# A change to a kernel

A Trainium2 kernel in raw Bass. Each change is traced through the code before it is run; then its result is given, and at the end why.

## The inputs

From the reference program:

~~~python
D_MODEL = 1024
BATCH = 1
SEQ = 2048
DEPTH = 2
N_META = 16
N_MIXERS = 2
N_CONV_LAYERS = (DEPTH + 1) // 2
N_GLA_LAYERS = DEPTH // 2
DN_ALPHA = (2 * DEPTH) ** 0.25
DN_BETA = (8 * DEPTH) ** -0.25
LN_EPS = 1e-5
RMS_EPS = 1e-6
CONV_CH = D_MODEL
CONV_TAPS = 31
CONV_IN = 3 * CONV_CH
GLA_HEADS = 4
GLA_DK = D_MODEL // 2
GLA_DV = D_MODEL
GLA_HK = GLA_DK // GLA_HEADS
GLA_HV = GLA_DV // GLA_HEADS
GLA_GATE_RANK = 16
GLA_TAU = 16.0
GLA_CHUNK = 64
GLA_IN = 2 * GLA_DK + 2 * GLA_DV + GLA_GATE_RANK
DEPTH_2 = 1
D_MIX = D_MODEL
D_ATTN = D_MIX // 2
D_POOL = D_MIX - D_ATTN
HEAD_DIM = 64
N_Q_HEADS = D_ATTN // HEAD_DIM
N_KV_HEADS = 2
Q_PER_KV = N_Q_HEADS // N_KV_HEADS
D_KV = N_KV_HEADS * HEAD_DIM
WINDOW = 128
BLOCK = 128
N_BUCKETS = 32
MAX_DISTANCE = 128
POOL_WINDOWS = (2, 4, 8, 16)
N_POOL_GROUPS = len(POOL_WINDOWS)
POOL_GROUP = D_POOL // N_POOL_GROUPS
D_IN = 2 * D_ATTN + 2 * D_KV + 2 * D_POOL
EPS = 1e-6
NEG = -1e30
_drawn_inputs = setup_inputs
def setup_inputs(seed=0):
    out = dict(first_inputs(seed))
    for name, value in second_inputs(seed + 1).items():
        if name != "x":
            out[name + "_2"] = value
    return out
def setup_inputs(seed=0):
    import zlib
    import numpy as np
    out = dict(_drawn_inputs(seed))
    spreads = {}
    factors = {'conv_b_in': 8.0,
     'conv_b_dw': 8.0,
     'conv_norm_g': 8.0,
     'conv_norm_b': 8.0,
     'conv_b_out': 2.975,
     'gla_b_a': 8.0,
     'gla_norm_g': 8.0,
     'attn_sink_2': 8.0}
    for name, (base, spread) in spreads.items():
        noise = np.random.default_rng([zlib.crc32(name.encode()), seed]).standard_normal(out[name].shape)
        drawn = base * np.exp(spread * noise) if base else spread * noise
        out[name] = __import__('jax').numpy.asarray(drawn.astype(out[name].dtype))
    for name, factor in factors.items():
        out[name] = (out[name] * factor).astype(out[name].dtype)
    return out
~~~

## The kernel

This version passes the check below. Parts that the changes do not touch are left out, as marked.

~~~python
from contextlib import ExitStack
import numpy as np
import concourse.bass as bass
from concourse import mybir
F32 = mybir.dt.float32
F16 = mybir.dt.float16
ACT = mybir.ActivationFunctionType
ALU = mybir.AluOpType
P = 128
D = 1024
KT = D // P
SEQ = 2048
META = 16
# ... lines 14 to 20 left out
WS = 256.0
# ... lines 22 to 24 left out
PRM_TAP, PRM_BDW, PRM_BA, PRM_BG, PRM_BZ, PRM_NG, PRM_NB = 0, 31, 32, 33, 34, 35, 36
NPRM = 37
# ... lines 27 to 34 left out
    def sb(self, name, shape, dt=F32):
        return self.ctx.enter_context(self.nc.sbuf_tensor(f"{self.stage}_{name}", shape, dt))
    def ps(self, name, shape, dt=F32):
        return self.ctx.enter_context(self.nc.psum_tensor(f"{self.stage}_{name}", shape, dt))
    def sem(self, name):
        self.sems.append(self.nc.alloc_semaphore(name=f"{self.stage}_{name}"))
        return self.sems[-1]
class Ahead:
    def __init__(self, nc):
        self.nc, self.sem, self.count = nc, nc.alloc_semaphore(name="loaded_ahead"), 0
# ... lines 45 to 56 left out
def three_pass(nc, out, w_hi, w_lo, x_hi, x_lo, first, last):
    nc.tensor.matmul(out, w_hi, x_hi, start=first, stop=False)
    nc.tensor.matmul(out, w_hi, x_lo, start=False, stop=False)
    return nc.tensor.matmul(out, w_lo, x_hi, start=False, stop=last)
# ... lines 61 to 78 left out
GROUP = 4 * P
# ... lines 80 to 112 left out
def conv_layer(nc, ahead, out_w, next_loads, xT, conv_w, conv_prm, gate_z, rows_in, vecs, rows_out, C, H_hi, H_lo):
    g_dram, b_dram, bias_dram = vecs
    with ExitStack() as ctx:
        m = Mem(nc, ctx, "cv")
        G, A, Z = 0, 1, 2
# ... lines 118 to 122 left out
        R, R0 = 3, 5
# ... lines 124 to 162 left out
        eps = rest[:, used + 34:used + 36]
# ... lines 164 to 324 left out
        with nc.Block() as block:
# ... lines 326 to 440 left out
            def _(act):
# ... lines 442 to 456 left out
                def gate(j, t):
# ... lines 458 to 461 left out
                    nc.scalar.activation(sig[:, i % 2, 0:w], bank(j, t, G), ACT.Tanh, scale=0.5 / WS,
                                         bias=col(j, PRM_BG)).then_inc(s_tanh, 1)
                    act.wait_ge(s_tanh, i + 1)
                    nc.scalar.activation(sig[:, i % 2, 0:w], sig[:, i % 2, 0:w], ACT.Copy, scale=0.5, bias=0.5).then_inc(s_sig, 1)
                def silu_z(j, t):
# ... lines 467 to 470 left out
                    nc.scalar.activation(zs[:, (n - 1) % 2, 0:TW[t]], bank(j, t, Z), ACT.Silu, scale=1.0 / WS,
                                         bias=col(j, PRM_BZ)).then_inc(s_sz, 1)
                def start_sum(U):
# ... lines 474 to 476 left out
                    nc.scalar.activation(acc_unit(U), window(U, TAPS - 1), ACT.Identity, scale=col(U // 2, TAPS - 1),
                                         bias=col(U // 2, PRM_BDW)).then_inc(s_init, 1)
# ... lines 479 to 539 left out
                def silu(T, k):
# ... lines 541 to 549 left out
                    nc.scalar.activation(silu_at(T, k), c_tile(T, k), ACT.Silu, scale=col(k, PRM_NG),
                                         bias=col(k, PRM_NB)).then_inc(c_sl, 1)
# ... lines 552 to 564 left out
                pv = prm[:, :].rearrange("p (j n) -> p j n", n=NPRM)
# ... lines 566 to 672 left out
                for s in range(NS + 2):
# ... lines 674 to 685 left out
                    if s < NS:
# ... lines 687 to 690 left out
                        nc.scalar.activation(tile(s), tile(s), ACT.Identity, scale=sd[0:n, b, 1:2],
                                             bias=sd[0:n, b, 2:3]).then_inc(s_u, 1)
# ... lines 693 to 698 left out
            def _(pool):
# ... lines 700 to 786 left out
                nc.gpsimd.affine_select(out=ident, in_=ident, compare_op=ALU.not_equal, fill=1.0, base=0,
                                        pattern=[[-1, P]], channel_multiplier=1).then_inc(s_id, 1)
# ... lines 789 to 895 left out
            def _(dve):
# ... lines 897 to 930 left out
                def first_tokens(q):
# ... lines 932 to 943 left out
                    bias = bass.AP(w.tensor, w.offset + j * NPRM + PRM_BDW, [list(w.ap[0]), [NPRM, 2], [0, META]])
# ... lines 945 to 1063 left out
def gla_out(nc, ahead, next_loads, rows_in, vecs, rows_out, pre_g, gs, bias_in, early_w, front, M, H_hi, H_lo):
    g_dram, b_dram = vecs
    with ExitStack() as ctx:
# ... lines 1067 to 1077 left out
        ident, eps = m.sb("ident", [P, P]), m.sb("eps", [P, 2])
# ... lines 1079 to 1115 left out
        with nc.Block() as block:
            @block.sync
            def _(sp):
# ... lines 1119 to 1127 left out
                for buf, v in ((g_bc, g_dram), (b_bc, b_dram), (pg_bc, pre_g)):
                    sp.dma_start(buf[:, :], bass.AP(v.tensor, v.offset, [[0, P], [1, D]])).then_inc(s_vec, 16)
# ... lines 1130 to 1152 left out
            def _(pool):
                nc.gpsimd.memset(ident[:, :], 0.0).then_inc(s_id, 1)
                pool.wait_ge(s_id, 1)
                nc.gpsimd.affine_select(out=ident[:, :], in_=ident[:, :], compare_op=ALU.not_equal, fill=1.0, base=0,
                                        pattern=[[-1, P]], channel_multiplier=1).then_inc(s_id, 1)
# ... lines 1158 to 1166 left out
            def _(act):
# ... lines 1168 to 1176 left out
                nc.scalar.activation(vec, pt[1][1][0:HEADS, :], ACT.Copy).then_inc(s_bs, 1)
                def first_norm(s):
                    b = s % 2
                    act.wait_ge(s_mv, s + 1)
                    nc.scalar.activation(sd[:, b, 0:1], mv[:, b, 1:2], ACT.Sqrt, bias=eps[:, 0:1]).then_inc(s_sd, 1)
                    act.wait_ge(s_nm, s + 1)
                    nc.scalar.activation(tile(s), tile(s), ACT.Identity, scale=sd[:, b, 1:2], bias=sd[:, b, 2:3]).then_inc(s_u, 1)
                def second_norm(s):
# ... lines 1185 to 1190 left out
                    nc.scalar.activation(s2[:, b, 1:2], s2[:, b, 0:1], ACT.Sqrt, scale=1.0 / D, bias=eps[:, 1:2]).then_inc(s_sd2, 1)
                def high(s):
                    for h in range(2):
                        act.wait_ge(s_tr, 2 * s + h + 1)
                        nc.scalar.activation(columns(H_hi, s, h), turned(s, h), ACT.Copy).then_inc(s_th, 1)
# ... lines 1196 to 1249 left out
            def _(dve):
                for i, e in enumerate((LN_EPS / ALPHA ** 2, RMS_EPS)):
                    nc.vector.memset(eps[:, i:i + 1], e).then_inc(s_eps, 1)
# ... lines 1253 to 1255 left out
                for h in range(2):
                    for k in range(KT):
# ... lines 1258 to 1263 left out
                        nc.vector.scalar_tensor_tensor(out=w_lo[:, k, half(h)], in0=w_in[:, k, half(h)],
                                                       scalar=gs[:, k % 2:k % 2 + 1], in1=w_hi[:, k, half(h)], op0=ALU.mult,
                                                       op1=ALU.subtract).then_inc(s_wl, 1)
# ... lines 1267 to 1292 left out
                def low(s):
                    for h in range(2):
                        dve.wait_ge(s_th, 2 * s + h + 1)
                        nc.vector.tensor_tensor(columns(H_lo, s, h), turned(s, h), columns(H_hi, s, h), ALU.subtract).then_inc(s_tl, 1)
                for s in range(NR + 2):
                    if s == END:
                        dve.wait_ge(s_bo, 16)
                        dve.wait_ge(s_kh, 1)
                        nc.vector.scalar_tensor_tensor(out=wkv[1][:, 0].rearrange("p k n -> p (k n)"), in0=attn_slot(M, 0), scalar=WS,
                                                       in1=wkv[0][:, 0].rearrange("p k n -> p (k n)"), op0=ALU.mult,
                                                       op1=ALU.subtract).then_inc(s_kl, 1)
# ... lines 1304 to 1315 left out
GH = 4
DK = D // 2 // GH
DV = D // GH
TAU = 16.0
BLK = 32
NB = P // BLK
NG = 1 + SEQ // GROUP
NCH = 1 + SEQ // P
# ... lines 1324 to 1326 left out
VSLOTS = 5
# ... lines 1328 to 1339 left out
def gla_first_loads(M, w_heads, w_a):
    src = [w_a[:, h * NPIECE:(h + 1) * NPIECE] for h in range(2)]
    src += [w_heads[0, :, q * NPIECE:(q + 1) * NPIECE] for q in range(PIECES)]
    return [(gla_slot(M, i), x) for i, x in enumerate(src)]
def gla_mix(nc, ahead, next_w, next_gain, w_heads, w_gate, M, H_hi, H_lo):
    with ExitStack() as ctx:
        m = Mem(nc, ctx, "gm")
        wqk = [m.sb("wqk_hi", [P, KT, 2 * DK], F16), m.sb("wqk_lo", [P, KT, 2 * DK], F16)]
        wvr = [m.sb("wvr_hi", [P, KT, 2 * DV], F16), m.sb("wvr_lo", [P, KT, 2 * DV], F16)]
# ... lines 1349 to 1358 left out
        smd = m.sb("block_logs", [P, NSM])
        sme = m.sb("block_decays", [P, 3, NSM])
        q1, k1 = m.sb("q_rel", [P, 2, GROUP]), m.sb("k_rel", [P, 2, GROUP])
        qi, kd = m.sb("q_inter", [P, 2, GROUP]), m.sb("k_state", [P, 2, GROUP])
        first = m.sb("first_group", [P, 4, META])
# ... lines 1364 to 1371 stand in the diff
        ident = m.sb("ident", [P, P])
        cst = m.sb("consts", [P, 3])
        zero, one, eps = cst[:, 0:1], cst[:, 1:2], cst[:, 2:3]
        loaded = ahead.count
        wa = [vr[:, s, :].bitcast(F16).rearrange("p (k n) -> p k n", k=KT) for s in (0, 1)]
        p_q, p_k, p_lg = m.ps("q", [P, 512]), m.ps("k", [P, 512]), m.ps("logit", [P, 512])
        p_vr = [m.ps(f"vr{b}", [P, 512]) for b in range(2)]
        p_at, p_o, p_s = m.ps("att", [P, 512]), m.ps("o", [P, 512]), m.ps("state_part", [P, 512])
        p_kd, p_ot = p_at[:, P:2 * P], p_s[:, DV:2 * DV]
# ... lines 1381 to 1385 left out
        s_c = m.sem("constants")
        s_a1p, s_a1 = m.sem("a1_psum"), m.sem("a1_done")
        s_lg, s_q, s_k = m.sem("logit_psum"), m.sem("q_psum"), m.sem("k_psum")
        s_x, s_ab, s_e, s_ln = m.sem("logit"), m.sem("abs"), m.sem("exp_abs"), m.sem("log1p")
        s_g, s_bm = m.sem("log_sigmoid"), m.sem("decay_rel")
        s_sc, s_sd = m.sem("scan"), m.sem("block_logs")
        s_se, s_eq, s_ek = m.sem("block_decays"), m.sem("exp_q"), m.sem("exp_k")
        s_q1, s_k1 = m.sem("q_rel"), m.sem("k_rel")
        s_kv = m.sem("group_ready")
# ... lines 1395 to 1404 stand in the diff
        Q = lambda hd, G: hd * (NG - 1) + G
        ROW = lambda hd, c: hd * (NCH - 1) + c
# ... lines 1407 to 1412 stand in the diff
            return hd * NCH + 4 * G + 1
        def buf(x, i, G, w):
            return x[:, G % 2, 0:w] if G else first[:, i, 0:w]
        def decays(G):
            return sme[:, G % 2 if G else 2, :]
        def projections_before(R):
            hd, c = R[0], R[2]
            if c in (1, 5, 9):
                return [(hd, (c + 3) // 4 + 1)]
            if c in (12, 13) and hd + 1 < GH:
                return [(hd + 1, c - 12)]
            return []
        def slots():
            for i in range(len(CHUNKS) + LEAD):
                R = CHUNKS[i - LEAD] if i >= LEAD else None
                V = CHUNKS[i] if i < len(CHUNKS) else None
                yield projections_before(R) if R else [(0, i)] if i < 2 else [], R, V
        def next_pieces(R):
            hd, c = R[0], R[2]
            if hd + 1 == GH:
                return ()
            return {9: range(0, 2), 10: range(2, QK_PIECES), 12: range(QK_PIECES, PIECES)}.get(c, ())
        LATE = (GH - 1) * NCH + NCH - 5
        def oT_bank(cc):
            return p_ot if cc < LATE else p_vr[cc % 2][:, 0:2 * P]
# ... lines 1438 to 1450 left out
        def staged(hd, q):
            if hd == 0:
                return gla_slot(M, 2 + q)
            return room(hd, q, q + 1) if hd < GH - 1 or q < WIDE_PIECES else wst[:, q % 2, :]
        with nc.Block() as block:
            @block.sync
            def _(sp):
                sp.dma_start(wg[:, :], w_gate[0]).then_inc(s_wg, 16)
                for hd in range(1, GH):
                    sp.wait_ge(s_wl, 2 + PIECES * hd)
                    for a in range(0, PIECES if hd < GH - 1 else WIDE_PIECES, 4):
                        sp.dma_start(room(hd, a, a + 4), w_heads[hd, :, a * NPIECE:(a + 4) * NPIECE]).then_inc(s_ww[a // 4], 16)
                    if hd == GH - 1:
# ... lines 1464 to 1468 left out
                    if hd == GH - 1:
# ... lines 1470 to 1473 left out
                sp.wait_ge(s_k, GH * NG)
                sp.wait_ge(s_vr, GH * NCH)
                ahead.load(sp, w_out_room(H_hi), w_out_rows(next_w))
            @block.gpsimd
            def _(pool):
                nc.gpsimd.memset(ident[:, :], 0.0).then_inc(s_c, 1)
# ... lines 1480 to 1487 stand in the diff
                                        pattern=[[1, P]], channel_multiplier=-1).then_inc(s_c, 1)
                def group(hd, G):
                    g = hd * NG + G
                    w, nb = (META, 1) if G == 0 else (GROUP, 4 * NB)
                    bl = w // nb
                    blocks = lambda x: x.rearrange("p (i n) -> p i n", n=bl)
# ... lines 1494 to 1496 left out
                    if G:
                        pool.wait_ge(s_q1, Q(hd, G))
                        if free is not None:
                            pool.wait_ge(s_o, ROWS(free))
                        nc.gpsimd.tensor_tensor(blocks(buf(qi, 2, G, w)), blocks(buf(q1, 0, G, w)), spread(e[:, OM:OM + nb], bl),
# ... lines 1502 to 1505 left out
                    nc.gpsimd.tensor_tensor(blocks(buf(kd, 3, G, w)), blocks(buf(k1, 1, G, w)), spread(e[:, OR:OR + nb], bl),
                                            ALU.mult).then_inc(s_kv, 1)
                    if G:
                        b = G % 2
                        if free is not None:
                            pool.wait_ge(s_at, ROWS(free))
                        for I in (1, 2, 3):
                            dec = e[:, OI[I]:OI[I] + 4 * (I + 1)].rearrange("p (c j) -> p c j", j=I + 1)
                            src = k1[:, b, :].rearrange("p (c j n) -> p c j n", c=4, n=BLK)
                            for c in range(4):
# ... lines 1516 to 1522 stand in the diff
            def _(act):
                nc.scalar.preload_act_table_set("natural_log_exp_and_others")
                act.wait_ge(ahead.sem, loaded)
                def split(hd, qs):
                    for q in qs:
                        if not (isinstance(hd, int) and hd == 0):
                            if hd < GH - 1 or q < WIDE_PIECES:
# ... lines 1530 to 1534 left out
                        if q >= QK_PIECES and (v := past(hd * NCH)) is not None:
                            act.wait_ge(s_vr, v)
                        nc.scalar.activation(piece(q)[0], staged(hd, q), ACT.Copy, scale=WS).then_inc(s_wh, 1)
                split(0, range(PIECES))
                act.wait_ge(s_c, NCONST + 2)
                for c in range(NG):
                    act.wait_ge(s_a1p, c + 1)
                    if c == 0:
                        nc.scalar.activation(a1m[:, :], p_lg[0:32, 0:META], ACT.Copy, scale=1.0 / WS).then_inc(s_a1, 1)
                    else:
                        r = slice(32 * (c - 1), 32 * c)
                        nc.scalar.activation(a1[r, :], (p_k, p_q)[c % 2][r, :], ACT.Copy, scale=1.0 / WS).then_inc(s_a1, 1)
                def gate(hd, G):
# ... lines 1548 to 1552 left out
                    if (v := past(Q(hd, max(G - 1, 0)))) is not None:
                        act.wait_ge(s_q1, v)
                    nc.scalar.activation(x, p_lg[:, 0:w], ACT.Identity, bias=wg[:, 4 * P:4 * P + 1]).then_inc(s_x, 1)
# ... lines 1556 to 1560 left out
                    nc.scalar.activation(l, l, ACT.Ln, bias=one).then_inc(s_ln, 1)
                    act.wait_ge(s_bm, g + 1)
                    if G:
                        nc.scalar.activation(l, x, ACT.Exp, scale=1.0 / TAU).then_inc(s_eq, 1)
                        act.wait_ge(s_eq, Q(hd, G))
# ... lines 1566 to 1573 left out
                def evac(hd, c, n):
                    cc = hd * NCH + c
                    pv, s = p_vr[cc % 2], vr[0:n, cc % VSLOTS, :]
                    rs = s[:, DV:2 * DV]
                    act.wait_ge(s_vr, cc + 1)
                    if (v := past(cc + 1 - VSLOTS)) is not None:
# ... lines 1580 to 1586 stand in the diff
                        nc.scalar.activation(rs, rs, ACT.Ln, bias=one[0:n, :]).then_inc(s_rl, 1)
                        act.wait_ge(s_rl, ROW(hd, c))
                        nc.scalar.activation(rs, rs, ACT.Exp, scale=-1.0).then_inc(s_rg, 1)
                def store_hi(hd, c, n):
                    act.wait_ge(s_ot, ROW(hd, c))
                    hi = mixed(hd, c, n)[0]
                    nc.scalar.activation(hi, oT_bank(hd * NCH + c).rearrange("p (j n) -> p j n", j=2)[:, :, 0:n], ACT.Copy).then_inc(s_hi, 1)
                def squares(hd, G, c, off, n):
                    row = ROW(hd, c)
                    act.wait_ge(s_o, row)
                    if row > 1:
                        act.wait_ge(s_og, row - 1)
# ... lines 1599 to 1605 stand in the diff
                    for group in before:
                        gate(*group)
                    if R and i > LEAD:
                        hd, G, c, off, n = CHUNKS[i - LEAD - 1]
                        if c:
                            store_hi(hd, c, n)
                    if V:
                        evac(V[0], V[2], V[4])
                    if R:
                        if R[2]:
                            squares(*R)
                        split(R[0] + 1, next_pieces(R))
                store_hi(GH - 1, NCH - 1, P)
            @block.tensor
            def _(pe):
                def tokens(G, off=0, n=None):
                    c0 = 0 if G == 0 else META + (G - 1) * GROUP + off
                    n = (META if G == 0 else GROUP) if n is None else n
                    return slice(c0, c0 + n), n
                for G in range(NG):
                    tk, n = tokens(G)
                    bank = p_lg if G == 0 else (p_k, p_q)[G % 2]
# ... lines 1628 to 1635 left out
                def project(hd, G):
# ... lines 1637 to 1648 left out
                    both = (p_q, slice(0, DK), s_q1, s_q, past(Q(hd, G - 1))), (p_k, slice(DK, 2 * DK), s_k1, s_k, past(g))
                    for bank, cols, free, done, v in both if G else both[1:]:
                        if v is not None:
                            pe.wait_ge(free, v)
                        for k in range(KT):
                            mm = three_pass(nc, bank[:, 0:n], wqk[0][:, k, cols], wqk[1][:, k, cols], H_hi[:, k, tk],
                                            H_lo[:, k, tk], k == 0, k == KT - 1)
                        mm.then_inc(done, 1)
                def project_vr(hd, G, c, off, n, between=None):
                    tk, _ = tokens(G, off, n)
                    if c == 0:
# ... lines 1660 to 1666 stand in the diff
                    for k in range(KT):
                        if k == KT // 2 and between:
                            between()
                        mm = three_pass(nc, p_vr[cc % 2][0:n, cols], H_hi[:, k, tk], H_lo[:, k, tk], wvr[0][:, k, cols],
                                        wvr[1][:, k, cols], k == 0, k == KT - 1)
                    mm.then_inc(s_vr, 1)
                def scores(hd, G, c, off, n):
                    cc, bl, w = hd * NCH + c, min(n, BLK), META if G == 0 else GROUP
# ... lines 1675 to 1682 stand in the diff
                                              buf(q1, 0, G, w)[:, off + I * bl:off + (I + 1) * bl], start=True, stop=True)
                    if c:
                        mm.then_inc(s_at, 1)
                    nc.tensor.transpose(p_kd[0:n, :], buf(kd, 3, G, w)[:, off:off + n], ident[:, :]).then_inc(s_kt, 1)
                def transpose_o(hd, c, n):
                    cc = hd * NCH + c
# ... lines 1689 to 1695 stand in the diff
                    for j in range(2):
                        mm = nc.tensor.transpose(oT_bank(cc)[:, j * P:j * P + n], og[0:n, j * P:(j + 1) * P], ident[0:n, 0:n])
# ... lines 1698 to 1720 stand in the diff
                    old = None
                    if R:
                        scores(*R)
                        if i > LEAD:
                            hd, G, c, off, n = CHUNKS[i - LEAD - 1]
                            if c:
                                old = lambda: transpose_o(hd, c, n)
                    if V:
                        hd2, G2, c2, off2, n2 = V
                        project_vr(hd2, G2, c2, off2, n2, old)
                    if R:
                        outputs(*R)
                    if old and not V:
                        old()
                transpose_o(GH - 1, NCH - 1, P)
            @block.vector
            def _(dve):
                dve.wait_ge(ahead.sem, loaded)
                for h in range(2):
# ... lines 1740 to 1742 left out
                    nc.vector.scalar_tensor_tensor(out=wa[1][:, 4 * h:4 * h + 4, :].rearrange("p k n -> p (k n)"),
                                                   in0=gla_slot(M, h), scalar=WS,
                                                   in1=wa[0][:, 4 * h:4 * h + 4, :].rearrange("p k n -> p (k n)"),
                                                   op0=ALU.mult, op1=ALU.subtract).then_inc(s_wl, 1)
                def split(hd, qs):
                    for q in qs:
                        hi, lo = piece(q)
                        dve.wait_ge(s_wh, hd * PIECES + q + 1)
                        nc.vector.scalar_tensor_tensor(out=lo, in0=staged(hd, q), scalar=WS, in1=hi, op0=ALU.mult,
                                                       op1=ALU.subtract).then_inc(s_wl, 1)
                split(0, range(PIECES))
                dve.wait_ge(s_c, NCONST + 2)
                def gate(hd, G):
                    g = hd * NG + G
                    w, nb = (META, 1) if G == 0 else (GROUP, 4 * NB)
                    bl = w // nb
# ... lines 1759 to 1761 left out
                    nc.vector.scalar_tensor_tensor(out=x, in0=x, scalar=0.0, in1=l, op0=ALU.min,
                                                   op1=ALU.subtract).then_inc(s_g, 1)
# ... lines 1764 to 1771 left out
                    mid = bb[:, :, bl // 2 - 1:bl // 2]
                    dve.wait_ge(s_sc, hd * NCH + chunks(G)[-1][0] + 1)
                    nc.vector.tensor_tensor(blocks(x), bb, spread(mid.rearrange("p i a -> p (i a)"), bl),
                                            ALU.subtract).then_inc(s_bm, 1)
# ... lines 1776 to 1784 left out
                    nc.vector.tensor_tensor(view(OR, nb).rearrange("p (c j) -> p c j", c=nch), spread(last, bpc), mids,
                                            ALU.subtract).then_inc(s_sd, 1)
                    nc.vector.tensor_copy(view(OL, nch), last).then_inc(s_sd, 1)
                    if G:
                        for I in (1, 2, 3):
# ... lines 1790 to 1796 stand in the diff
                        dve.wait_ge(ready[1], count)
                        if (v := past(chunks_done(*before_it(hd, G)))) is not None:
                            if G:
                                dve.wait_ge(s_at, ROWS(v))
                            dve.wait_ge(s_kv, KV(*before_it(hd, G)))
                        nc.vector.scalar_tensor_tensor(out=out, in0=psum[:, 0:w], scalar=scale, in1=e,
                                                       op0=ALU.mult, op1=ALU.mult).then_inc(done, 1)
                def store_lo(hd, c, n):
                    dve.wait_ge(s_hi, ROW(hd, c))
                    hi, lo = mixed(hd, c, n)
                    nc.vector.tensor_tensor(lo, oT_bank(hd * NCH + c).rearrange("p (j n) -> p j n", j=2)[:, :, 0:n], hi,
                                            ALU.subtract).then_inc(s_lo, 1)
                def rows(hd, G, c, off, n):
                    cc, bl = hd * NCH + c, min(n, BLK)
                    if c:
                        dve.wait_ge(s_at, ROW(hd, c))
# ... lines 1813 to 1829 stand in the diff
                    dve.wait_ge(s_ds, cc + 1)
                    if (v := past(ROW(hd, c))) is not None:
                        dve.wait_ge(s_o, v)
                    if c == 0:
                        nc.vector.tensor_copy(S[:, :], p_s[:, 0:DV]).then_inc(s_S, 1)
                        return
                    e = OL + (c - 1) % 4
                    dve.wait_ge(s_S, cc)
                    nc.vector.scalar_tensor_tensor(out=S[:, :], in0=S[:, :], scalar=decays(G)[:, e:e + 1],
                                                   in1=p_s[:, 0:DV], op0=ALU.mult, op1=ALU.add).then_inc(s_S, 1)
                    dve.wait_ge(s_rst, ROW(hd, c))
                    dve.wait_ge(s_rs, ROW(hd, c))
                    nc.vector.scalar_tensor_tensor(out=og[0:n, :], in0=p_o[0:n, 0:DV], scalar=ss[0:n, 2:3],
                                                   in1=vr[0:n, cc % VSLOTS, DV:2 * DV], op0=ALU.mult,
                                                   op1=ALU.mult).then_inc(s_og, 1)
                for i, (before, R, V) in enumerate(slots()):
                    for group in before:
                        gate(*group)
                    if R:
                        rows(*R)
                        if i > LEAD:
# ... lines 1851 to 1856 stand in the diff
                        state(*R)
                        split(R[0] + 1, next_pieces(R))
                store_lo(GH - 1, NCH - 1, P)
HD = 64
QT = D // 2 // P
BAND = 3 * P
NBLK = SEQ // P
HEADS = 2 * QT
# ... lines 1865 to 1879 left out
def attn_first_loads(M, w_kv, w_tiles):
    half = [slice(h * (WCOLS // 2), (h + 1) * (WCOLS // 2)) for h in range(2)]
    return [(attn_slot(M, 2 * i + h), w[:, half[h]]) for i, w in enumerate((w_kv, w_tiles[0])) for h in range(2)]
# ... lines 1883 to 1886 left out
def attn_mix(nc, ahead, next_w, w_tiles, sink, copies, early_w, front, M, H_hi, H_lo):
    with ExitStack() as ctx:
# ... lines 1889 to 1894 left out
        bias = m.sb("bias", [P, HEADS, BAND + 1])
# ... lines 1896 to 1898 left out
        sb = m.sb("probs", [P, 3, 2, BAND + 1])
# ... lines 1900 to 1908 left out
        p_q, p_g = front[:, 0, :], front[:, 1, :]
        p_s, p_t = m.ps("p_scores", [P, 2, 512]), m.ps("p_probsT", [P, 2, 512])
# ... lines 1911 to 1913 left out
        s_in, s_c = m.sem("small_loaded"), m.sem("constants")
# ... lines 1915 to 1918 left out
        s_vh, s_vl = m.sem("v_hi_done"), m.sem("v_lo_done")
        s_q, s_g, s_qe, s_ql = m.sem("q_psum"), m.sem("gate_psum"), m.sem("qT_hi_done"), m.sem("qT_lo_done")
# ... lines 1921 to 1926 left out
        NCONST = 3
# ... lines 1928 to 1941 left out
        with nc.Block() as block:
            @block.sync
            def _(sp):
                skew = bass.AP(copies.tensor, copies.offset + P - 1, [[PITCH - 1, P], [(P + 1) * PITCH, HEADS], [1, BAND]])
                sp.dma_start(bias[:, :, 0:BAND], skew).then_inc(s_bias, 16)
# ... lines 1947 to 1958 left out
            def _(pool):
                nc.gpsimd.memset(ident[:, :], 0.0).then_inc(s_c, 1)
                nc.gpsimd.memset(one[:, :], 1.0).then_inc(s_c, 1)
                pool.wait_ge(s_c, 2)
                nc.gpsimd.affine_select(out=ident[:, :], in_=ident[:, :], compare_op=ALU.not_equal, fill=1.0, base=0,
                                        pattern=[[-1, P]], channel_multiplier=1).then_inc(s_c, 1)
# ... lines 1965 to 1969 left out
                def store_lo(g):
                    hi, lo = mixed(g)
                    pool.wait_ge(s_hi, g + 1)
                    nc.gpsimd.tensor_tensor(lo, og[:, :], hi, ALU.subtract).then_inc(s_lo, 1)
# ... lines 1974 to 1979 left out
            def _(act):
                nc.scalar.preload_act_table_set("natural_log_exp_and_others")
                def split(i, h, buf):
# ... lines 1983 to 1986 left out
                    nc.scalar.activation(set_piece(buf, h), staged(i, h), ACT.Copy, scale=WS).then_inc(s_wh, 1)
                split(0, 1, wkv[0])
                for T in range(NBLK // 4):
                    if T >= 2:
                        act.wait_ge(s_kp, T - 1)
                    nc.scalar.activation(kT[0][:, T * GROUP:(T + 1) * GROUP], k_bank(T), ACT.Copy, scale=1.0 / WS).then_inc(s_kh, 1)
                    if T < 2:
                        split(1, T, w[0])
                for T in range(NBLK // 4):
                    act.wait_ge(s_vp, T + 1)
                    nc.scalar.activation(v_block(0, T), p_t[:, T % 2, :], ACT.Copy, scale=1.0 / WS).then_inc(s_vh, 1)
                act.wait_ge(s_c, NCONST)
                def q_evac(g):
                    act.wait_ge(s_q, g + 1)
                    if g >= 2:
                        act.wait_ge(s_s, 4 * (g - 1))
                    nc.scalar.activation(qT[0][:, g % 2, :], p_q, ACT.Copy, scale=HD ** -0.5).then_inc(s_qe, 1)
                def gate(g):
# ... lines 2005 to 2010 left out
                    nc.scalar.activation(sg[:, par, :], sg[:, par, :], ACT.Ln, bias=one[:, :]).then_inc(s_gl, 1)
# ... lines 2012 to 2014 left out
                def evac_probs(U):
# ... lines 2016 to 2019 left out
                    for h in range(2):
                        nc.scalar.activation(pts[0][:, U % 2, h, 0:nk * P], p_t[:, h, 0:nk * P], ACT.Copy, scale=WS).then_inc(s_pe, 1)
                def exps(U):
                    r, wd = U % 3, band(U % NBLK)[1] * P + 1
                    act.wait_ge(s_nm, U + 1)
                    for h in range(2):
                        nc.scalar.activation(sb[:, r, h, 0:wd], sb[:, r, h, 0:wd], ACT.Exp, scale=-1.0,
                                             bias=nm[:, r, h:h + 1], accum_out=sm[:, r, h:h + 1]).then_inc(s_ex, 1)
                def store_hi(g):
                    act.wait_ge(s_og, g + 1)
                    nc.scalar.activation(mixed(g)[0], og[:, :], ACT.Copy).then_inc(s_hi, 1)
                for U in range(NU + 4):
# ... lines 2032 to 2034 left out
                    if U < NU:
                        exps(U)
                        last = p == QT - 1
                        if n == 10 and not last:
                            act.wait_ge(s_q, g + 2)
# ... lines 2040 to 2047 left out
                        if U in (NU - 12, NU - 10):
# ... lines 2049 to 2051 left out
                            nc.scalar.activation(pool_piece(wu[0], h), attn_slot(M, 4 + h), ACT.Copy, scale=WS).then_inc(s_uh, 1)
# ... lines 2053 to 2056 left out
            def _(pe):
# ... lines 2058 to 2064 left out
                for T in range(NBLK // 4):
                    if T >= 2:
                        pe.wait_ge(s_vl, T - 1)
# ... lines 2068 to 2087 left out
                pe.wait_ge(s_c, NCONST)
                pe.wait_ge(s_vl, NBLK // 4)
# ... lines 2090 to 2137 left out
                for U in range(NU + 3):
                    parts = [(), ()]
                    if U < NU:
# ... lines 2141 to 2147 left out
                        parts = [ks[:len(ks) // 2], ks[len(ks) // 2:]]
# ... lines 2149 to 2278 left out
def pool_final(nc, ahead, w_pool_in, pool_w, pool_scale, edges, w_out, post_g, rows_in, rows_out, early_w, front, M, H_hi, H_lo):
    G = len(WINDOWS)
# ... lines 2281 to 2283 left out
    with ExitStack() as ctx:
# ... lines 2285 to 2295 left out
        ss = m.sb("stats", [P, 2, 4])
        eps = m.sb("eps", [P, 1])
# ... lines 2298 to 2308 left out
        s_in, s_c, s_ps = m.sem("small_loaded"), m.sem("constants"), m.sem("scale_done")
# ... lines 2310 to 2620 left out
def program(nc, xT, x_rows, conv_w, conv_prm, conv_w_out, conv_b_out, ln_g, ln_b, gla_w, gla_w_a, gla_w_gate,
# ... lines 2622 to 2627 left out
    with ExitStack() as ctx:
# ... lines 2629 to 2637 left out
        front = ctx.enter_context(nc.psum_tensor("front", [P, 2, 512], F32))
# ... lines 2639 to 2699 left out
~~~

## The check

Each version is built for the chip and then run in the instruction-level simulator with its race detector on. The run must end, and the outputs must be finite and agree with the reference within bounds. A version can fail by a data race, a semaphore race, a deadlock, NaN or inf, wrong values, a read of memory that it has not written, or a refusal by the build. The simulator fills memory that was never written with NaN and refuses most reads of bytes that still belong to an earlier tile.

## Change 1, to the kernel above

~~~diff
--- before.py
+++ after.py
@@ -1364,8 +1364,8 @@
         kv = [None] + [m.sb(f"k_block{I}", [P, 2, 4, (I + 1) * BLK]) for I in (1, 2, 3)]
         vr = m.sb("v_r", [P, VSLOTS, 2 * DV])
         S = m.sb("state", [P, DV])
-        att = m.sb("attT", [P, P])
-        kdn = m.sb("k_state_rows", [P, P])
+        att = [m.sb("attT_hi", [P, P], F16), m.sb("attT_lo", [P, P], F16)]
+        kdn = [m.sb("k_rows_hi", [P, P], F16), m.sb("k_rows_lo", [P, P], F16)]
         og = m.sb("gated", [P, DV])
         ss = m.sb("o_stats", [P, 3])
         mask = m.sb("mask", [P, P])
@@ -1395,10 +1395,11 @@
         s_vr, s_v, s_re, s_rl, s_rg, s_rs = (m.sem("vr_psum"), m.sem("v_done"), m.sem("r_exp"), m.sem("r_log"),
                                              m.sem("r_sigmoid"), m.sem("r_silu"))
         s_at, s_kt, s_am, s_kdn = m.sem("att_psum"), m.sem("kdT_psum"), m.sem("att_masked"), m.sem("kd_rows")
+        s_vl, s_aml, s_amk, s_kdl = m.sem("v_lo_done"), m.sem("att_lo"), m.sem("att_lo_masked"), m.sem("kd_rows_lo")
         s_o, s_ds, s_S = m.sem("o_psum"), m.sem("dS_psum"), m.sem("state_done")
         s_sq, s_l2, s_rst, s_og = m.sem("o_squares"), m.sem("o_log"), m.sem("o_rstd"), m.sem("gated")
         s_ot, s_hi, s_lo = m.sem("oT_psum"), m.sem("mixed_hi"), m.sem("mixed_lo")
-        NCONST = 6
+        NCONST = 7
         SD = lambda hd, G: hd * (2 + 6 * (NG - 1)) + 2 + 6 * G
         KV = lambda hd, G: hd * (1 + 5 * (NG - 1)) + 1 + 5 * G
         AM = lambda hd, c: hd * NB * (NCH - 1) + NB * c
@@ -1407,6 +1408,8 @@
         ROWS = lambda chunks: chunks - (chunks + NCH - 1) // NCH
         LEAD = NCH - 13
         CHUNKS = [(hd, G, c, off, n) for hd in range(GH) for G in range(NG) for c, off, n in chunks(G)]
+        def v_half(h, cc, n):
+            return vr[0:n, cc % VSLOTS, 0:DV].bitcast(F16)[:, h * DV:(h + 1) * DV]
         def before_it(hd, G):
             return (hd - 1, 0) if G == 0 else (hd, G - 2) if G >= 3 else (hd - 1, G + 2)
         def chunks_done(hd, G):
@@ -1480,8 +1483,9 @@
                 nc.gpsimd.memset(mask[:, :], 1.0).then_inc(s_c, 1)
                 for i, v in enumerate((0.0, 1.0, RMS_EPS)):
                     nc.gpsimd.memset(cst[:, i:i + 1], v).then_inc(s_c, 1)
-                nc.gpsimd.memset(att[:, :], 0.0).then_inc(s_c, 1)
-                pool.wait_ge(s_c, 6)
+                for a in att:
+                    nc.gpsimd.memset(a[:, :], 0.0).then_inc(s_c, 1)
+                pool.wait_ge(s_c, 7)
                 nc.gpsimd.affine_select(out=ident[:, :], in_=ident[:, :], compare_op=ALU.not_equal, fill=1.0, base=0,
                                         pattern=[[-1, P]], channel_multiplier=1).then_inc(s_c, 1)
                 nc.gpsimd.affine_select(out=mask[:, :], in_=mask[:, :], compare_op=ALU.is_ge, fill=0.0, base=0,
@@ -1516,7 +1520,13 @@
                                 i = nc.gpsimd.tensor_tensor(kv[I][:, b, c, :].rearrange("p (j n) -> p j n", n=BLK),
                                                             src[:, c, 0:I + 1, :], spread(dec[:, c, :], BLK), ALU.mult)
                             i.then_inc(s_kv, 1)
+                def masked_lo(hd, c):
+                    pool.wait_ge(s_aml, AM(hd, c))
+                    nc.gpsimd.affine_select(out=att[1][:, :], in_=att[1][:, :], compare_op=ALU.is_ge, fill=0.0, base=0,
+                                            pattern=[[1, P]], channel_multiplier=-1).then_inc(s_amk, 1)
                 for before, R, V in slots():
+                    if R and R[2]:
+                        masked_lo(R[0], R[2])
                     for hd, G in before:
                         group(hd, G)
             @block.scalar
@@ -1580,7 +1590,7 @@
                         act.wait_ge(s_ds, v)
                         if ROWS(v):
                             act.wait_ge(s_og, ROWS(v))
-                    nc.scalar.activation(s[:, 0:DV], pv[0:n, 0:DV], ACT.Copy, scale=1.0 / WS).then_inc(s_v, 1)
+                    nc.scalar.activation(v_half(0, cc, n), pv[0:n, 0:DV], ACT.Copy, scale=1.0 / WS).then_inc(s_v, 1)
                     if c:
                         nc.scalar.activation(rs, pv[0:n, DV:2 * DV], ACT.Exp, scale=-1.0 / WS).then_inc(s_re, 1)
                         act.wait_ge(s_re, ROW(hd, c))
@@ -1599,7 +1609,7 @@
                         act.wait_ge(s_ot, row - 1)
                     nc.scalar.activation(og[0:n, :], p_o[0:n, 0:DV], ACT.Square, accum_out=ss[0:n, 0:1]).then_inc(s_sq, 1)
                     act.wait_ge(s_sq, row)
-                    nc.scalar.activation(ss[0:n, 1:2], ss[0:n, 0:1], ACT.Ln, scale=1.0 / DV, bias=eps[0:n, :]).then_inc(s_l2, 1)
+                    nc.scalar.activation(ss[0:n, 1:2], ss[0:n, 0:1], ACT.Ln, scale=1.0 / (DV * WS * WS), bias=eps[0:n, :]).then_inc(s_l2, 1)
                     act.wait_ge(s_l2, row)
                     nc.scalar.activation(ss[0:n, 2:3], ss[0:n, 1:2], ACT.Exp, scale=-0.5).then_inc(s_rst, 1)
                 for i, (before, R, V) in enumerate(slots()):
@@ -1660,7 +1670,7 @@
                         pe.wait_ge(s_wl, 2 + (hd + 1) * PIECES)
                     cc = hd * NCH + c
                     if (v := past(cc - 1)) is not None:
-                        pe.wait_ge(s_v, v)
+                        pe.wait_ge(s_vl, v)
                         if ROWS(v):
                             pe.wait_ge(s_rs, ROWS(v))
                     cols = slice(0, 2 * DV if c else DV)
@@ -1675,8 +1685,8 @@
                     pe.wait_ge(s_kv, KV(hd, G))
                     if cc:
                         if AM(hd, max(c - 1, 0)):
-                            pe.wait_ge(s_am, AM(hd, max(c - 1, 0)))
-                        pe.wait_ge(s_kdn, cc)
+                            pe.wait_ge(s_aml, AM(hd, max(c - 1, 0)))
+                        pe.wait_ge(s_kdl, cc)
                     for I in range(n // bl if c else 0):
                         keys = kv[I][:, G % 2, (c - 1) % 4, :] if I else buf(k1, 1, G, w)[:, off:off + bl]
                         mm = nc.tensor.matmul(p_at[0:(I + 1) * bl, I * bl:(I + 1) * bl], keys,
@@ -1689,7 +1699,7 @@
                     pe.wait_ge(s_og, ROW(hd, c))
                     pe.wait_ge(s_S, cc + 1)
                     if cc == LATE:
-                        pe.wait_ge(s_v, GH * NCH)
+                        pe.wait_ge(s_vl, GH * NCH)
                         pe.wait_ge(s_rs, GH * (NCH - 1))
                     if cc >= LATE + 2:
                         pe.wait_ge(s_lo, ROW(hd, c) - 2)
@@ -1698,23 +1708,23 @@
                     mm.then_inc(s_ot, 1)
                 def outputs(hd, G, c, off, n):
                     cc, w = hd * NCH + c, META if G == 0 else GROUP
-                    v_ = vr[0:n, cc % VSLOTS, 0:DV]
-                    pe.wait_ge(s_v, cc + 1)
+                    v_ = [v_half(h, cc, n) for h in range(2)]
+                    pe.wait_ge(s_vl, cc + 1)
                     if c:
                         pe.wait_ge(s_S, cc)
                         if (v := past(ROW(hd, c) - 1)) is not None:
                             pe.wait_ge(s_og, v)
                             pe.wait_ge(s_sq, v)
                         nc.tensor.matmul(p_o[0:n, 0:DV], buf(qi, 2, G, w)[:, off:off + n], S[:, :], start=True, stop=False)
-                        pe.wait_ge(s_am, AM(hd, c))
-                        nc.tensor.matmul(p_o[:, 0:DV], att[0:n, :], v_, start=False, stop=True).then_inc(s_o, 1)
-                    pe.wait_ge(s_kdn, cc + 1)
+                        pe.wait_ge(s_amk, ROW(hd, c))
+                        three_pass(nc, p_o[:, 0:DV], att[0][0:n, :], att[1][0:n, :], *v_, False, True).then_inc(s_o, 1)
+                    pe.wait_ge(s_kdl, cc + 1)
                     if (v := past(cc)) is not None:
                         pe.wait_ge(s_S, v)
                         if cc <= LATE and ROWS(v):
                             pe.wait_ge(s_lo, ROWS(v))
                             pe.wait_ge(s_hi, ROWS(v))
-                    nc.tensor.matmul(p_s[:, 0:DV], kdn[0:n, :], v_, start=True, stop=True).then_inc(s_ds, 1)
+                    three_pass(nc, p_s[:, 0:DV], kdn[0][0:n, :], kdn[1][0:n, :], *v_, True, True).then_inc(s_ds, 1)
                 for i, (before, R, V) in enumerate(slots()):
                     for group in before:
                         project(*group)
@@ -1790,7 +1800,7 @@
                             mi = mids[:, :, I:I + 1].rearrange("p c a -> p (c a)")
                             nc.vector.tensor_tensor(view(OI[I], 4 * (I + 1)).rearrange("p (c j) -> p c j", c=4),
                                                     spread(mi, I + 1), mids[:, :, 0:I + 1], ALU.subtract).then_inc(s_sd, 1)
-                    both = ((p_q, buf(q1, 0, G, w), l, (s_q, s_eq), Q(hd, G), DK ** -0.5 / WS, s_q1),
+                    both = ((p_q, buf(q1, 0, G, w), l, (s_q, s_eq), Q(hd, G), DK ** -0.5, s_q1),
                             (p_k, buf(k1, 1, G, w), x, (s_k, s_ek), g + 1, 1.0 / WS, s_k1))
                     for psum, out, e, ready, count, scale, done in both if G else both[1:]:
                         dve.wait_ge(ready[0], count)
@@ -1813,17 +1823,27 @@
                     dve.wait_ge(s_kt, cc + 1)
                     if c and (v := past(ROW(hd, c) - 1)) is not None:
                         dve.wait_ge(s_o, v)
-                    for I in range(n // bl if c else 0):
-                        r, t = slice(0, (I + 1) * bl), slice(I * bl, (I + 1) * bl)
-                        nc.vector.tensor_tensor(att[r, t], p_at[r, t], mask[r, t], ALU.mult).then_inc(s_am, 1)
+                    parts = [(slice(0, (I + 1) * bl), slice(I * bl, (I + 1) * bl)) for I in range(n // bl if c else 0)]
+                    for r, t in parts:
+                        nc.vector.tensor_tensor(att[0][r, t], p_at[r, t], mask[r, t], ALU.mult).then_inc(s_am, 1)
                     if (v := past(cc)) is not None:
                         dve.wait_ge(s_ds, v)
-                    nc.vector.tensor_copy(kdn[0:n, :], p_kd[0:n, :]).then_inc(s_kdn, 1)
+                    nc.vector.tensor_copy(kdn[0][0:n, :], p_kd[0:n, :]).then_inc(s_kdn, 1)
+                    for I, (r, t) in enumerate(parts):
+                        dve.wait_ge(s_am, AM(hd, c - 1) + I + 1)
+                        nc.vector.tensor_tensor(att[1][r, t], p_at[r, t], att[0][r, t], ALU.subtract).then_inc(s_aml, 1)
+                    dve.wait_ge(s_kdn, cc + 1)
+                    nc.vector.tensor_tensor(kdn[1][0:n, :], p_kd[0:n, :], kdn[0][0:n, :], ALU.subtract).then_inc(s_kdl, 1)
+                def v_lo(hd, c, n):
+                    cc = hd * NCH + c
+                    dve.wait_ge(s_v, cc + 1)
+                    nc.vector.scalar_tensor_tensor(out=v_half(1, cc, n), in0=p_vr[cc % 2][0:n, 0:DV], scalar=1.0 / WS,
+                                                   in1=v_half(0, cc, n), op0=ALU.mult, op1=ALU.subtract).then_inc(s_vl, 1)
                 def gate_r(hd, c, n):
                     cc = hd * NCH + c
                     rs = vr[0:n, cc % VSLOTS, DV:2 * DV]
                     dve.wait_ge(s_rg, ROW(hd, c))
-                    nc.vector.scalar_tensor_tensor(out=rs, in0=p_vr[cc % 2][0:n, DV:2 * DV], scalar=1.0 / WS, in1=rs,
+                    nc.vector.scalar_tensor_tensor(out=rs, in0=p_vr[cc % 2][0:n, DV:2 * DV], scalar=1.0 / (WS * WS), in1=rs,
                                                    op0=ALU.mult, op1=ALU.mult).then_inc(s_rs, 1)
                 def state(hd, G, c, off, n):
                     cc = hd * NCH + c
@@ -1851,6 +1871,8 @@
                             hd, G, c, off, n = CHUNKS[i - LEAD - 1]
                             if c:
                                 store_lo(hd, c, n)
+                    if V:
+                        v_lo(V[0], V[2], V[4])
                     if V and V[2]:
                         gate_r(V[0], V[2], V[4])
                     if R:
~~~

### Trace

1. Hunks in order.
   - `att` and `kdn` become F16 hi/lo pairs: 512 bytes each per partition before, 256+256 now.
   - Semaphores `s_vl, s_aml, s_amk, s_kdl` are added, and `NCONST` goes from 6 to 7.
   - `v_half` views `vr[..., 0:DV]` as two F16 halves.
   - Pool: two `att` memsets, wait 7, and a new `masked_lo` in each slot with c>0.
   - ACT: v goes to `v_half(0)`, and the Ln scale gains 1/WS².
   - PE: `s_v` becomes `s_vl`, `s_am` becomes `s_aml`, `s_kdn` becomes `s_kdl`, `s_amk` is new, and two matmuls become `three_pass`.
   - DVE: the q scale loses 1/WS, lo parts of `att` and `kdn` are written, `v_lo` is added, and the `gate_r` scale becomes 1/WS².

2. Constants count. Pool increments `s_c` for ident 1, mask 1, cst 3 and att 2, which is 7. `pool.wait_ge(s_c, 7)` covers exactly these. Two affine_selects bring it to 9 = `NCONST + 2`, the value ACT and DVE wait for. DVE's first write to `att` therefore follows both memsets.

3. Scales. `p_q` holds WS·q, and `DK ** -0.5` alone leaves q1 at WS times its old value. `qi` and the scores both come from q1, so `p_o` is WS·o, while `S` stays unscaled. Squares give WS²·o², undone by `1.0 / (DV * WS * WS)`. `og = p_o * rstd * rs` has one spare WS, removed by the second WS in `gate_r`. The sums agree.

4. `v_half` bytes: 256 F32 words are 1024 bytes. As F16 that is 512 elements, half 0 at 0..255 and half 1 at 256..511. The r half at `DV:2*DV` is untouched. `v_half(0)` is written by ACT (`s_v`) and `v_half(1)` by DVE (`s_vl`). PE reads both after `s_vl >= cc+1`, and `s_vl` follows `s_v`. Slot reuse is gated by `act.wait_ge(s_ds, v)` in `evac`; `s_ds` sits on the last of three matmuls, and the Trainium skill's tensor engine page states that matmuls complete in program order. DVE's half inherits that order through `s_v`.

5. `att` counts. NCH=17, NB=4, so `AM(hd, c)` = 64hd+4c. For c=1, hd=0, `s_am` reaches 4 and the lo loop waits 0+1..0+4. `s_aml` reaches 4, Pool waits 4, and `s_amk` becomes 1 = `ROW(0,1)`. A middle case, hd=1, c=9: `s_aml` 100, `s_amk` 25 = 16+9. The last: 256 and 64. All match.
   - Is the removed PE wait on `s_am` missed? `s_amk` follows `s_aml`, and each `s_aml` writer waited on its `s_am`, so att hi is ordered too.
   - Reuse: chunk c+1's DVE writes wait `s_o >= ROW-1`, which follows both PE's reads and Pool's in-place select.

6. Masking of lo. At masked cells `p_at - 0` is the raw score, possibly large in F16. The select with `[[1, P]]` and multiplier -1 keeps j-p>=0, the mask's own expression, and replaces the rest by 0. Unwritten blocks hold the memset's zeros. Whether a visible score exceeds F16 range depends on inputs not printed; the printed lines give no sign of it.

7. `p_at` bank (scores and `p_kd`). PE rewrites it only after `s_aml >= AM(hd, c-1)` and `s_kdl >= cc`, both after the last DVE reads. At c=0 of head 1, `AM(1,0)`=64 covers all of head 0. `kdn` is rewritten after `s_ds >= cc`, and DVE's lo reads hi after `s_kdn >= cc+1`. Closed.

8. Accumulation. `p_o` starts with the qi·S matmul and `three_pass(..., False, True)` adds three more, with no other write to that bank between. `p_s` uses start on its first pass only; `transpose_o` is issued inside `project_vr` or after `outputs`, never among the three. Contraction is 16 partitions at c=0 and 128 otherwise. Operands are F16 on both sides, and each DVE op has one PSUM input. Legal.

9. Deadlock? LEAD=4. In a slot, Pool runs `masked_lo(R)` before `group`. Does `scores(R)` need a group from the same slot? c=5 issues group 3 (chunks 9–12), c=9 group 4, and c=13 group 1 of the next head, so the group needed was issued in an earlier slot. DVE's `rows` follow its gate, whose waits point to earlier slots. `v_lo` waits ACT's `evac(V)`, which waits `project_vr(V)`, which waits `s_vl >= cc-1` from two chunks back. In the tail, 68 chunks: cc=63=`LATE` waits `s_vl >= 68`, met in slot 67. No cycle.

10. `p_vr` bank, PE side. `project_vr(cc)` overwrites the bank of cc-2. `s_vl >= cc-1` covers `v_lo` there, and `s_rs` covers ACT's Exp and `gate_r`. Closed.

11. `p_vr` bank, ACT against DVE. In `evac`, ACT runs the v copy (`s_v`) and at once, for c>0, `activation(rs, pv[0:n, DV:2 * DV], ACT.Exp, ...)` incrementing `s_re`. Both read bank cc%2. DVE's new `v_lo` does only `dve.wait_ge(s_v, cc + 1)` and then reads `p_vr[cc % 2][0:n, 0:DV]`, the same 2 KiB bank on the same partitions. What orders it with the Exp?
   - Candidates ahead of it on DVE: `gate`, in a slot that has one, waits ACT's `gate`, which stands before `evac(V)`, PE's `project` and earlier work; `rows(R)` waits `s_at`, `s_kt`, `s_o`, `s_ds`, all of R four chunks back or of the chunk before it; `store_lo` waits `s_hi`, which ACT raises before `evac(V)`. None follows `s_re` of chunk cc.
   - The reverse: ACT waits nothing from `v_lo` before the Exp.
   - Before the change DVE first touched this bank in `gate_r`, after `s_rg`, hence after the Exp.

   First trip with c>0 is cc=1: `s_v` reaches 2, ACT's next instruction is the Exp on bank 1, and DVE's `v_lo` on bank 1 is released by the same event. Every later chunk with r repeats this. The columns are disjoint and both are reads, so values in a byte-level model stay right. The Trainium skill's PSUM page, however, states that a ScalarE read with a VectorE read on one bank and quadrant collides, disjoint columns included, and asks for guards by bank.

12. Other shared banks: DVE's `p_s` reads and ACT's `p_ot` reads are separated by `s_S` in `transpose_o` and by `s_hi`/`s_lo` in `outputs`. ACT's squares on `p_o` precede DVE through `s_rst`. Step 11 is the only new unordered pair.

13. Weighing: arithmetic, counts, reuse and slot order close. The one fault is the unordered ACT/DVE access to one `p_vr` bank, present from cc=1 on. The remaining doubt is whether the detector counts two reads as a bank conflict. The expected failure is a PSUM bank conflict between the Exp and `v_lo`.

Verdict before the run: it fails with a data race (chance of passing: 42 in 100).

### Result

The version failed with a data race.

~~~text
PsumBankConflict: PSUM bank conflict (core 0): DVE READ(gm_vr1) and the earlier Activation READ(gm_vr1) both use PSUM bank 4, partitions 0-31, and nothing orders them: the earlier instruction is Activation instruction #624 and engine DVE is only synchronized with Activation instructions through #623.
Prior Instruction I-9005 : ACT Activation out=[dt.float32@gm_v_r_set+768:[[2560, 128], [1, 256]]] in=[dt.float32@gm_vr1_set+256:[[512, 128], [1, 256]], 0, -0.00390625, 0] func=ActivationFunctionType.Exp  update:S[gm_r_exp]++1
Current Instruction I-15443 : DVE TensorScalarPtr wait:S[gm_v_done]>=2 out=[dt.float16@gm_v_r_set+1280:[[5120, 128], [1, 256]]] in=[dt.float32@gm_vr1_set:[[512, 128], [1, 256]], 0.00390625, dt.float16@gm_v_r_set+1024:[[5120, 128], [1, 256]]] op0=AluOpType.mult reverse0=False op1=AluOpType.subtract reverse1=False apply_transpose=False is_tensor_scalar_addr=False is_scalar_tensor_tensor=True is_tensor_tensor_scan=False negate_second_output=False  update:S[gm_v_lo_done]++1
~~~

## Trying a fix

Step 11 found this fault: Activation #624 is the Exp of chunk 1 that raises `gm_r_exp`, and DVE's `v_lo`, released by `gm_v_done`>=2, reads the same `gm_vr1` bank, synchronized only through #623. For every chunk with r, `v_lo` needs a wait on `s_re`.

~~~diff
--- before.py
+++ after.py
@@ -1838,4 +1838,6 @@
                     cc = hd * NCH + c
                     dve.wait_ge(s_v, cc + 1)
+                    if c:
+                        dve.wait_ge(s_re, ROW(hd, c))
                     nc.vector.scalar_tensor_tensor(out=v_half(1, cc, n), in0=p_vr[cc % 2][0:n, 0:DV], scalar=1.0 / WS,
                                                    in1=v_half(0, cc, n), op0=ALU.mult, op1=ALU.subtract).then_inc(s_vl, 1)
~~~

`s_re` reaches `ROW(hd, c)` when ACT's Exp has finished its read of the bank, and ACT's next two steps touch only SBUF, so `v_lo` is alone there. At c=0 no Exp exists and `s_v` suffices. ACT needs nothing from `v_lo` before that Exp, so no cycle arises. What remains is a hidden second fault, such as F16 range in the score tiles now that q1 carries WS. Chance of passing: 87 in 100.

The patched version passed the check.

The run confirms the added wait on `s_re` and the change's other counts, waits and scales as the simulator tests them; the patched version was not run on a chip. The patch cures the fault. It gives up only the overlap of `v_lo` with ACT's `Exp` on one bank, and keeps the whole change. The F16 range that the forecast feared held for the check's inputs, which proves nothing for larger scores.

## Why change 1 failed

The rule that decides the case is on the Trainium skill's PSUM page: engines are to be kept apart by bank and quadrant, not by address.

A run on the chip could go wrong too, where the two reads overlap in time. That page measures a ScalarE read against a VectorE read there as a collision that raises an error and mostly returns wrong data.

The trace in hindsight. The forecast of a failure was right, and step 11 decided it. One clause of step 9 is false: the waits of DVE's `gate` do not all point to earlier slots, since `dve.wait_ge(ready[0], count)` and `dve.wait_ge(ready[1], count)` wait for PE's `project` and ACT's `gate` of the same group in the same slot. Those two stand at the head of that slot on their engines, so the conclusion of no cycle is not harmed. Recounted, these hold: 7 and 9 on `s_c`; 100 and 25 at hd = 1, c = 9; 256 and 64 at the end; 68 chunks, `LATE` 63. The result settles step 13's doubt: two reads on disjoint columns do count as a bank conflict. The patched version keeps the slot order of step 9 and ran to its end, so no deadlock showed. Step 6 left the F16 range of the scores open. The patched version keeps the larger `WS` scale, and its outputs were finite and within bounds for the check's inputs; other inputs stay open.

To carry over. When a change gives a second engine a read of a PSUM bank, list every access that the first engine makes to that bank on the same quadrants, and check that each is ordered either before the new read or after it, not just the one that produced the needed data; two reads of different columns still conflict.
